# A change to a kernel

A Trainium2 kernel in raw Bass. Each change is traced through the code before it is run; then its result is given, and at the end why.

## The inputs

From the reference program:

~~~python
D_MODEL = 1024
BATCH = 1
SEQ = 1024
DEPTH = 1
MIX_W = D_MODEL
M_HEADS = 4
M_HEAD_DIM = MIX_W // (2 * M_HEADS)
M_W = M_HEADS * M_HEAD_DIM
M_CHUNK = 128
CONV_K = 5
N_GATE = 4 * M_HEADS
A_HEADS = 4
A_V_DIM = (MIX_W - M_W) // A_HEADS
A_NOPE = A_V_DIM
A_ROPE = A_NOPE // 2
A_W = A_HEADS * A_V_DIM
Q_LORA = 3 * D_MODEL // 8
KV_LORA = D_MODEL // 4
ROPE_BASE = 10000.0
Q_BLOCK = 128
N_GROUPS = 4
EXP_PER_GROUP = 8
N_EXPERTS = N_GROUPS * EXP_PER_GROUP
TOP_K = 2
D_EXPERT = D_MODEL // 2
MOE_BLOCK = 128
POS_OFFSET_MAX = 1024
LN_EPS = 1e-5
RMS_EPS = 1e-6
IN_SIZES = (M_W, M_W, M_W, M_W, N_GATE, Q_LORA, KV_LORA, A_ROPE)
N_IN = 4 * M_W + N_GATE + Q_LORA + KV_LORA + A_ROPE
kernel_name = 'hymba_mlstm_mla_hmoe_deepnorm_encoder'
_drawn_inputs = setup_inputs
def setup_inputs(seed: int = 0) -> dict:
    key = jax.random.key(seed)
    ks = iter(jax.random.split(key, 48))
    f32 = jnp.float32
    L, D = DEPTH, D_MODEL
    beta = (8.0 * DEPTH) ** -0.25
    def nrm(shape, scale):
        return scale * jax.random.normal(next(ks), shape, f32)
    x = nrm((BATCH, SEQ, D), 1.0)
    c = nrm((BATCH, D), 1.0)
    positions = (jnp.arange(SEQ, dtype=jnp.int32)[None, :]
                 + jax.random.randint(next(ks), (BATCH, 1), 0, POS_OFFSET_MAX, dtype=jnp.int32))
    fb = jnp.linspace(3.0, 6.0, M_HEADS, dtype=f32)
    zb = jnp.zeros((M_HEADS,), f32)
    gate_base = jnp.stack([zb, fb, zb, fb])
    return {
        'x': x,
        'c': c,
        'positions': positions,
        'w_ada': nrm((L, D, 6 * D), 0.5 * D ** -0.5),
        'b_ada': nrm((L, 6 * D), 0.02),
        'w_in': nrm((L, D, N_IN), D ** -0.5),
        'conv_w': nrm((L, CONV_K, 2 * M_W), CONV_K ** -0.5),
        'conv_b': nrm((L, 2 * M_W), 0.02),
        'gate_b': gate_base[None] + nrm((L, 4, M_HEADS), 0.1),
        'mh_norm_g': 1.0 + nrm((L, M_W), 0.02),
        'q_norm_g': 1.0 + nrm((L, Q_LORA), 0.02),
        'kv_norm_g': 1.0 + nrm((L, KV_LORA), 0.02),
        'w_uq': nrm((L, Q_LORA, A_HEADS * (A_NOPE + A_ROPE)), Q_LORA ** -0.5),
        'w_ukv': nrm((L, KV_LORA, A_HEADS * (A_NOPE + A_V_DIM)), KV_LORA ** -0.5),
        'attn_norm_g': 1.0 + nrm((L, A_W), 0.02),
        'w_out': nrm((L, MIX_W, D), beta * MIX_W ** -0.5),
        'ln1_g': 1.0 + nrm((L, D), 0.02),
        'ln1_b': nrm((L, D), 0.02),
        'w_rg': nrm((L, D, N_GROUPS), D ** -0.5),
        'b_rg': nrm((L, N_GROUPS), 0.01),
        'w_re': nrm((L, D, N_EXPERTS), D ** -0.5),
        'b_re': nrm((L, N_EXPERTS), 0.01),
        'w_gate': nrm((L, N_EXPERTS, D, D_EXPERT), D ** -0.5),
        'w_up': nrm((L, N_EXPERTS, D, D_EXPERT), D ** -0.5),
        'w_down': nrm((L, N_EXPERTS, D_EXPERT, D), beta * D_EXPERT ** -0.5),
        'ln2_g': 1.0 + nrm((L, D), 0.02),
        'ln2_b': nrm((L, D), 0.02),
    }
def setup_inputs(seed=0):
    import zlib
    import numpy as np
    out = dict(_drawn_inputs(seed))
    spreads = {}
    factors = {'conv_b': 8.0,
     'mh_norm_g': 22.0,
     'q_norm_g': 8.0,
     'kv_norm_g': 4.097,
     'attn_norm_g': 14.253,
     'b_rg': 8.0,
     'b_re': 5.828,
     'ln2_g': 7.73,
     'ln2_b': 7.83}
    for name, (base, spread) in spreads.items():
        noise = np.random.default_rng([zlib.crc32(name.encode()), seed]).standard_normal(out[name].shape)
        drawn = base * np.exp(spread * noise) if base else spread * noise
        out[name] = jnp.asarray(drawn.astype(out[name].dtype))
    for name, factor in factors.items():
        out[name] = (out[name] * factor).astype(out[name].dtype)
    return out
~~~

## The kernel

This version passes the check below. Parts that the changes do not touch are left out, as marked.

~~~python
from contextlib import ExitStack, contextmanager
import numpy as np
import concourse.bass as bass
from concourse import mybir
F32 = mybir.dt.float32
I32 = mybir.dt.int32
ALU = mybir.AluOpType
ACT = mybir.ActivationFunctionType
AX = mybir.AxisListType.X
P = 128
D = 1024
T = 1024
TT = T // P
KD = D // P
H = 4
HD = 128
QL, KVL, RO = 384, 256, 64
# ... lines 18 to 25 left out
ASCALE = (HD + RO) ** -0.5
BIG = 1e30
EARLY = 2 * D // 512
# ... lines 29 to 36 left out
PC = 256
# ... lines 38 to 67 left out
        self.eng, self.sem, self.n, self.off = eng, sem, 0, 0
    def link(self, ins):
        ins.then_inc(self.sem, 1)
        self.n += 1
        self.eng.wait_ge(self.sem, self.off + self.n if self.n else self.off)
# ... lines 73 to 88 left out
class Kernel:
    def __init__(self, nc, ins, out):
        self.nc, self.i, self.out = nc, ins, out
        self.ctx = ExitStack()
        self.live = []
        self.scratch_dram()
    def sb(self, name, shape, dt=F32, ctx=None):
        return (ctx or self.ctx).enter_context(self.nc.sbuf_tensor(name, shape, dt))
    def sem(self, name):
        self.live.append(self.nc.alloc_semaphore(name=name))
        return self.live[-1]
# ... lines 100 to 113 left out
            self.ps = self.ctx.enter_context(nc.psum_tensor("ps", [P, 8, 512], F32))
# ... lines 115 to 153 left out
    def c(self, at, n=P, parts=P):
        return self.cst[0:parts, at:at + n]
    def keep_clocked(self, bank, n):
        for _ in range(n):
            self.nc.tensor.matmul(self.ps[:, bank, :], self.c(C_ID), self.cst[:, 0:512], start=True, stop=True)
    def project_tokens(self):
        nc, ps, cst, mod = self.nc, self.ps, self.cst, self.mod
# ... lines 161 to 170 left out
        s_v, s_one, s_zr = self.sem("proj_dve"), self.sem("ones_col"), self.sem("zero_row_ready")
# ... lines 172 to 182 left out
        with ExitStack() as x, nc.Block() as block:
# ... lines 184 to 195 left out
            ident = self.c(C_ID)
            SH, SC = 0, 1
# ... lines 198 to 222 left out
            def _(dve):
                ch = Chain(dve, s_v)
                def normed(t):
# ... lines 226 to 236 left out
                    nc.vector.tensor_scalar(xn[:, j], xs[:, j], mv[:, 0:1], ve[:, 1:2], ALU.subtract, ALU.mult).then_inc(s_xn, 1)
                    dve.wait_ge(s_xn, t + 1)
                def turned(t):
                    dve.wait_ge(s_tr, t + 1)
                    nc.vector.tensor_copy(self.uT[:, 4:KD, t * P:(t + 1) * P], ps[:, 2 * t + 1, :].rearrange("p (k t) -> p k t", k=4)).then_inc(s_ud, 1)
# ... lines 242 to 255 left out
                def values(t, n, bank):
                    dve.wait_ge(s_g[0], n)
                    nc.vector.tensor_copy(self.vaug[:, t, :, 0:HD], ps[:, bank, :].rearrange("p (h d) -> p h d", h=H)).then_inc(s_e[0], 1)
# ... lines 259 to 291 left out
            def _(act):
# ... lines 293 to 298 left out
                def partial(i):
# ... lines 300 to 303 left out
                    nc.scalar.copy(part[:, i % 2, 0:n], ps[:, 7, 0:n]).then_inc(s_part, 1)
                def std(t):
                    act.wait_ge(s_var, t + 1)
                    nc.scalar.activation(ve[:, 1:2], ve[:, 0:1], ACT.Sqrt).then_inc(s_std, 1)
                def turned(t):
                    act.wait_ge(s_tr, t + 1)
                    nc.scalar.copy(self.uT[:, 0:4, t * P:(t + 1) * P], ps[:, 2 * t, :].rearrange("p (k t) -> p k t", k=4)).then_inc(s_ua, 1)
                def modulated(t):
                    act.wait_ge(s_tr, t + 1)
                    for k in range(4):
                        op = nc.scalar.activation(self.uT[:, k, t * P:(t + 1) * P], ps[:, 0, k * P:(k + 1) * P], ACT.Identity,
                                                  bias=modc[:, SH, k:k + 1], scale=modc[:, SC, k:k + 1])
# ... lines 316 to 319 left out
                def latents(t):
                    act.wait_ge(s_g[3], t + 1)
                    nc.scalar.copy(self.ckv[:, t, :], ps[:, 5, 0:256])
                    nc.scalar.copy(self.kr[:, t, :], ps[:, 5, 256:320]).then_inc(s_e[3], 1)
                def first_latents(t):
                    at = first_at[t][3][1]
                    nc.scalar.copy(self.ckv[:, t, CKV2:KVL], ps[:, 5, at:at + KVL - CKV2])
                    nc.scalar.copy(self.kr[:, t, :], ps[:, 5, at + KVL - CKV2:at + 208]).then_inc(s_e[3], 1)
# ... lines 328 to 354 left out
            def _(pe):
# ... lines 356 to 370 left out
                def turn(t, bank):
                    pe.wait_ge(s_xn, t + 1)
                    for k in range(KD):
                        mm = nc.tensor.transpose(ps[:, bank + k // 4, (k % 4) * P:(k % 4 + 1) * P], xn[:, t % 2, k * P:(k + 1) * P], ident)
                    mm.then_inc(s_tr, 1)
# ... lines 376 to 432 left out
    def project_channels(self, up):
        nc, ps = self.nc, self.ps
# ... lines 435 to 439 left out
        s_cw, s_v, s_pad = self.sem("conv_w_loaded"), self.sem("conv_dve"), self.sem("conv_pad")
# ... lines 441 to 461 left out
        with ExitStack() as x, nc.Block() as block:
# ... lines 463 to 487 left out
            ang, kk, tmp = rest[:, 0], rest[:, 1:3], rest[:, 3]
# ... lines 489 to 492 left out
            def _(sp):
# ... lines 494 to 525 left out
                for d in range(2):
                    at = d * (TT - 1) * P
                    sp.dma_start(self.mb0[:, d], self.md[d][:, at:at + P].partition_broadcast(P)).then_inc(self.s_mb[d][0], 16)
# ... lines 529 to 536 left out
            def _(pe):
                m_ = nc.tensor
# ... lines 539 to 560 left out
                m_.transpose(ps[0:64, 5, 0:P], ahc[:].rearrange("p d h c -> p (d h c)"), self.c(C_ID)).then_inc(s_at, 1)
# ... lines 562 to 564 left out
                m_.transpose(ps[:, 6, 0:64], mT[:], self.cst[0:64, C_ID:C_ID + 64]).then_inc(s_mc, 1)
# ... lines 566 to 573 left out
            def _(act):
# ... lines 575 to 578 left out
                a.activation(flat(nf[:]), flat(nf[:]), ACT.Exp).then_inc(s_e, 1)
                act.wait_ge(s_e, 1)
                a.activation(flat(nf[:]), flat(nf[:]), ACT.Ln, bias=1.0).then_inc(s_l, 1)
# ... lines 582 to 586 left out
                for c in range(7):
# ... lines 588 to 591 left out
                    a.copy(raw[:, j, 2:T + 2], ps[:, 2 * j:2 * j + 2, :].rearrange("p a b -> p (a b)")).then_inc(s_raw[j], 1)
# ... lines 593 to 596 left out
                a.copy(raw[:, 1, 2:T // 2 + 2], ps[:, 2, :]).then_inc(s_lraw, 1)
                act.wait_ge(s_mb, 1)
                a.activation(flat(self.emm[:]), flat(mcol[:, 0]), ACT.Exp, scale=-1.0).then_inc(s_fin, 1)
                act.wait_ge(s_f, 1)
                a.activation(flat(self.wg[:]), flat(self.wg[:]), ACT.Exp).then_inc(s_fin, 1)
                a.activation(flat(self.dec[:]), flat(self.dec[:]), ACT.Exp).then_inc(s_fin, 1)
                act.wait_ge(s_lmm, 2)
                a.copy(raw[:, 1, T // 2 + 2:T + 2], ps[:, 3, :]).then_inc(s_lraw, 1)
# ... lines 605 to 608 left out
            def _(dve):
# ... lines 610 to 612 left out
                v.memset(raw[:, :, T + 2:T + 4], 0.0).then_inc(s_pad, 1)
# ... lines 614 to 634 left out
                v.scalar_tensor_tensor(out=flat(lf[:]), in0=f, scalar=0.0, in1=flat(nf[:]), op0=ALU.min, op1=ALU.subtract).then_inc(s_lf, 1)
# ... lines 636 to 643 left out
                x1, x2, sn, cs = self.kr[:, :, 0:32], self.kr[:, :, 32:64], self.tab[:, 0], self.tab[:, 1]
# ... lines 645 to 682 left out
                def turned():
                    dve.wait_ge(s_at, 1)
                    v.tensor_copy(aT[:, 0:P], ps[0:64, 5, 0:P]).then_inc(s_atc, 1)
                    v.tensor_copy(aT[:, P:P + 1], ps[0:64, 5, P:P + 1]).then_inc(s_atc, 1)
# ... lines 687 to 695 left out
                def factors():
# ... lines 697 to 701 left out
                    for d in range(2):
                        ch.link(v.tensor_tensor(self.wg[:, d], self.acol[:, d], mend[:, d, 1], ALU.subtract))
                        op = v.tensor_tensor(self.dec[:, d], self.mext[:, d, 1:TT + 1, :], mend[:, d, 1], ALU.subtract)
# ... lines 705 to 711 left out
                turned()
# ... lines 713 to 721 left out
    def mlstm(self, up):
        nc, ps = self.nc, self.ps
        N = ("mm", "w", "a", "sc", "kt", "p", "kw", "q", "o", "cm", "h", "cn")
        S = {n: [self.sem(f"ml_{n}{d}") for d in range(2)] for n in N}
        s_mb = self.s_mb
        s_v, s_c0 = self.sem("ml_dve"), self.sem("ml_state0")
# ... lines 728 to 738 left out
        with ExitStack() as x, nc.Block() as block:
            sb = lambda n, s: self.sb(n, s, ctx=x)
            mb1, w, ab, p, q, kw = (sb(n, [P, 2, H, P]) for n in ("m_spread_odd", "W", "ab", "pT", "qs", "kw"))
# ... lines 742 to 751 left out
            cols = lambda i, d: slice(chunk(i, d) * P, (chunk(i, d) + 1) * P)
            @block.sync
            def _(sp):
                def modulation(n):
                    if n > 1:
                        sp.wait_ge(s_lp, n - 1)
                    at = EARLY * 512 + n * PC
                    sp.dma_start(w_late[n % 2], w_ada[:, :, at:at + PC]).then_inc(s_lw[n % 2], 16)
# ... lines 760 to 764 left out
                def bias(r):
                    at = EARLY * 512 + r * D
                    sp.dma_start(late_rows[r], self.i["b_ada"][at:at + D].partition_broadcast(P)).then_inc(s_lb[r], 16)
                maxima(*HALVES[2])
                maxima(*HALVES[3])
                bias(0)
# ... lines 771 to 773 left out
                for k in range(len(HALVES) - 2):
# ... lines 775 to 777 left out
                    if k % 4 == 1 and k // 4 < 3:
                        bias(k // 4 + 1)
# ... lines 780 to 785 left out
            def _(act):
                a = nc.scalar
                def decays(i, d):
# ... lines 789 to 792 left out
                    for h in range(H):
                        op = a.activation(ab[:, d, h, :], mb[i % 2][:, d, h, :], ACT.Exp, bias=self.mext[:, d, c + 1, h:h + 1], scale=-1.0)
                    op.then_inc(S["a"][d], 1)
                    act.wait_ge(S["mm"][d], i + 1)
                    for h in range(H):
                        op = a.activation(w[:, d, h, :], w[:, d, h, :], ACT.Exp, bias=self.acol[:, d, c, h:h + 1], scale=-1.0)
# ... lines 799 to 808 left out
                def kept(i, d):
# ... lines 810 to 812 left out
                    a.copy(self.hdir[:, 1 - d, chunk(i, d), :], ps[:, d, :]).then_inc(s_keep[d], 1)
# ... lines 814 to 819 left out
                for k in range(len(HALVES)):
# ... lines 821 to 825 left out
                    a.copy(part[:], ps[:, 7, 0:PC]).then_inc(s_lpc, 1)
# ... lines 827 to 830 left out
                    if k == len(HALVES) - 4:
                        a.copy(tn[:, QL + KVL:].rearrange("p (a b c) -> p a b c", a=1, b=2), self.kr2[:, 0:1]).then_inc(s_kr, 1)
# ... lines 833 to 839 left out
            def _(pe):
                t = nc.tensor
                def scores(i, d):
                    if i >= TT // 2:
                        return
                    if i > 0:
                        pe.wait_ge(S["p"][d], i)
                        pe.wait_ge(s_keep[d], i)
                    for h in range(H):
                        m = t.matmul(ps[:, d, h * P:(h + 1) * P], self.qkT[:, 4 + h, cols(i, d)], self.qkT[:, h, cols(i, d)], start=True, stop=True)
                    m.then_inc(S["sc"][d], 1)
# ... lines 851 to 906 left out
                scores(0, 0)
                key_turns(0, 0)
                scores(0, 1)
# ... lines 910 to 912 left out
                for k, (i, d) in enumerate(HALVES):
# ... lines 914 to 919 left out
                    if k + 2 < len(HALVES):
                        scores(*HALVES[k + 2])
# ... lines 922 to 924 left out
            def _(dve):
                v = nc.vector
                ch = Chain(dve, s_v)
# ... lines 928 to 989 left out
                                        ALU.mult).then_inc(s_n, 1)
                    rows(i, d)
                    state(i, d)
                    if k + 2 < len(HALVES):
                        weighted(*HALVES[k + 2])
# ... lines 995 to 1000 stand in the diff
        nc, ps = self.nc, self.ps
        s_w, s_wkv, s_gg, s_v = self.sem("w_uq_loaded"), self.s_wkv, self.s_gg, self.sem("lat_dve")
        s_n, s_kr, s_tr, s_cT = self.s_lat
        s_tre = self.sem("krT_copied")
        s_qn, s_kn, s_qr, s_va = (self.sem(n) for n in ("qn_product", "kn_product", "qr_product", "va_product"))
        s_qne, s_kne, s_qrot, s_vae, s_qrt, s_qrte = (self.sem(n) for n in ("qn_copied", "kn_copied", "qr_rotated", "va_copied", "qr_transposed", "qrT_copied"))
        self.qnT = self.sb("qnT", [P, TT + 1, H, P], ctx=at)
        self.qrT = self.sb("qrT", [P, TT + 1, 2, P], ctx=at)
        self.knT = self.sb("knT", [P, H, T], ctx=at)
        self.krT = self.sb("krT", [P, T], ctx=at)
        self.va = self.sb("va", [P, TT, H * HD], ctx=at)
        s_cen, s_sq, s_var, s_std = (self.sem(n) for n in ("mln_centred", "mln_squared", "mln_var", "mln_std"))
        NL = QL // P + KVL // P
        with ExitStack() as x, nc.Block() as block:
            wq = self.sb("w_uq", [P, QL // P, H * (HD + RO)], ctx=x)[:]
            wkv = self.wkv
            sq = self.sb("mln_sq", [P, H, HD], ctx=x)[:]
            sm = self.sb("mln_sum", [P, 2, H], ctx=x)
            by_head = lambda ap: ap.rearrange("p (h e) -> p h e", h=H)
# ... lines 1020 to 1028 stand in the diff
                sp.dma_start(wq, self.i["w_uq"].rearrange("(k p) n -> p k n", p=P)).then_inc(s_w, 16)
            @block.gpsimd
            def _(pool):
                nc.gpsimd.memset(self.qnT[:, TT:TT + 1], 0.0)
                nc.gpsimd.memset(self.qrT[:, TT:TT + 1], 0.0)
            @block.vector
            def _(dve):
                v = nc.vector
                ch = Chain(dve, s_v)
                for s in (s_kne, s_qrot):
                    dve.sem_inc(s, 1)
                def norm(t):
                    dve.wait_ge(s_tr, t)
                    ch.link(v.tensor_tensor(tn[:, 0:QL].unsqueeze(1), self.cq[:, bass.ds(t, 1), :],
                                            self.rlat[:, 0, bass.ds(t, 1)].unsqueeze(2).to_broadcast([P, 1, QL]), ALU.mult))
                    v.tensor_tensor(tn[:, QL:QL + KVL].unsqueeze(1), self.ckv[:, bass.ds(t, 1), :],
                                    self.rlat[:, 1, bass.ds(t, 1)].unsqueeze(2).to_broadcast([P, 1, KVL]), ALU.mult).then_inc(s_n, 1)
                def rotate(t):
# ... lines 1047 to 1063 stand in the diff
                    ch.link(v.tensor_scalar_mul(sm[:, 0], sm[:, 0], 1.0 / HD))
                    v.tensor_tensor(hf(t), hf(t), bc(sm[:, 0]), ALU.subtract).then_inc(s_cen, 1)
                    dve.wait_ge(s_cen, t + 1)
                def variance(t):
                    dve.wait_ge(s_sq, t + 1)
                    ch.link(v.tensor_reduce(sm[:, 1], sq, AX, ALU.add))
# ... lines 1070 to 1078 left out
                for t in range(TT):
                    if t > 0 and t + 1 < TT:
                        norm(t + 1)
                    gated(t)
                    if t + 1 < TT:
                        centred(t + 1)
# ... lines 1085 to 1090 stand in the diff
                for s in (s_qne, s_vae, s_tre, s_qrte):
                    act.sem_inc(s, 1)
                def key_tile(t):
                    act.wait_ge(s_tr, t)
                    a.copy(tn[:, QL + KVL:].rearrange("p (a b c) -> p a b c", a=1, b=2), self.kr2[:, bass.ds(t, 1)]).then_inc(s_kr, 1)
                def turned(t, j):
                    act.wait_ge(s_tr, t + 1)
                    for l in range(NL):
                        op = a.mul(cT[j][:, l, :], ps[:, l // 4, (l % 4) * P:(l % 4 + 1) * P], gg[:, l:l + 1])
# ... lines 1100 to 1111 stand in the diff
                        act.wait_ge(s_var, t)
                    a.activation(sq, hf(t), ACT.Square).then_inc(s_sq, 1)
                def std(t):
                    act.wait_ge(s_var, t + 1)
                    a.activation(sm[:, 1], sm[:, 1], ACT.Sqrt).then_inc(s_std, 1)
                a.copy(self.krT[:, 0:P], ps[:, NL // 4, (NL % 4) * P:(NL % 4 + 1) * P]).then_inc(s_tre, 1)
# ... lines 1118 to 1132 stand in the diff
                ident = self.c(C_ID)
                pe.sem_inc(s_qrt, 1)
                nq = QL // P
                def turn(t):
                    pe.wait_ge(s_n, t + 1)
                    pe.wait_ge(s_kr, t + 1)
                    pe.wait_ge(s_tre, t + 1)
                    for j in range(NL + 1):
                        m = m_.transpose(ps[:, j // 4, (j % 4) * P:(j % 4 + 1) * P], tn[:, j * P:(j + 1) * P], ident)
                    m.then_inc(s_tr, 1)
                def products1(t, j):
                    pe.wait_ge(s_cT, t + 1)
                    pe.wait_ge(s_wkv, 16)
                    pe.wait_ge(s_kne, t + 1)
                    for h in range(H):
                        for k in range(KVL // P):
                            m = m_.matmul(ps[:, 3, h * P:(h + 1) * P], wkv[:, k, h * 256:h * 256 + P], cT[j][:, nq + k, :],
                                          start=k == 0, stop=k == KVL // P - 1)
                    m.then_inc(s_kn, 1)
                    pe.wait_ge(s_vae, t + 1)
                    for k in range(KVL // P):
                        m = m_.matmul(ps[:, 5, :], cT[j][:, nq + k, :], wkv[:, k, :].rearrange("p (h e) -> p h e", h=H)[:, :, HD:],
                                      start=k == 0, stop=k == KVL // P - 1)
                    m.then_inc(s_va, 1)
                    pe.wait_ge(s_w, 16)
                    pe.wait_ge(s_qrot, t + 1)
                    for k in range(nq):
                        m = m_.matmul(ps[:, 4, 0:H * RO], cT[j][:, k, :], wq[:, k, :].rearrange("p (h e) -> p h e", h=H)[:, :, HD:],
# ... lines 1161 to 1195 stand in the diff
                sp.dma_start(self.wo[:], self.i["w_out"].rearrange("(k p) n -> p k n", p=P)).then_inc(self.s_wo, 16)
# ... lines 1197 to 1213 stand in the diff
                    m.then_inc(s_t, 1)
                def out(n, h):
                    j = h % 2
                    pe.wait_ge(s_oe, n + 1)
# ... lines 1218 to 1226 stand in the diff
                        pe.wait_ge(s_p, n + 1)
                        turn(0)
# ... lines 1229 to 1235 stand in the diff
                        out(n, 2 * g)
                        pe.wait_ge(s_ta, n + 2)
                        out(n + 1, 2 * g + 1)
# ... lines 1239 to 1250 stand in the diff
                        a.copy(pT[:, 0, 4:8, :], ps[:, 5, :].rearrange("p (k t) -> p k t", k=4)).then_inc(s_ta, 1)
                    else:
                        a.copy(pT[:, 1].rearrange("p k t -> p (k t)"), ps[:, 4:6, :].rearrange("p a b -> p (a b)")).then_inc(s_ta, 1)
# ... lines 1254 to 1275 stand in the diff
                def out(n, t, h):
                    j = h % 2
# ... lines 1278 to 1286 stand in the diff
                        n = t * H + 2 * g
                        turned(n)
                        dve.wait_ge(s_oe, n + 2)
# ... lines 1290 to 1297 stand in the diff
    def output_projection(self):
        nc, ps, mod = self.nc, self.ps, self.mod
        s_x, s_w, s_ag, s_row, s_v, s_osq, s_oms, s_ostd, s_oan = (self.sem(n) for n in (
            "x_all_loaded", "w_router_loaded", "attn_g_loaded", "ln1_rows_loaded", "op_dve", "oa_squared", "oa_var", "oa_std", "oa_normed"))
        s_ht, s_hT, s_y, s_ye = (self.sem(n) for n in ("h_half_turned", "hT_half_ready", "y_half_product", "y_half_read"))
        s_v1, s_s1, s_v2, s_s2, s_u, s_ut, s_uT, s_l, s_le = (self.sem(n) for n in (
# ... lines 1304 to 1307 left out
        with ExitStack() as x, nc.Block() as block:
            sb = lambda n, s: self.sb(n, s, ctx=x)
            x1 = sb("x1", [P, TT, D])
# ... lines 1311 to 1326 left out
            def _(sp):
                sp.dma_start(ag[:], self.i["attn_norm_g"].partition_broadcast(P)).then_inc(s_ag, 16)
                sp.dma_start(x1[:], self.i["x"].rearrange("(t p) d -> p t d", p=P)).then_inc(s_x, 16)
# ... lines 1330 to 1336 left out
                for t in range(TT):
                    sp.wait_ge(s_x1, t + 1)
                    sp.dma_start(x1_t[t], x1[:, t, :]).then_inc(s_x1st, 16)
# ... lines 1340 to 1346 left out
            def _(act):
                a = nc.scalar
                def squared(t):
                    if t > 0:
                        act.wait_ge(s_osq, t)
                    a.activation(sqh[:], self.oa[:, t, :], ACT.Square, accum_out=ro[:, t:t + 1]).then_inc(s_osq, 1)
                def turned(t):
                    for half in range(2):
                        act.wait_ge(s_ht, 2 * t + half + 1)
                        if t > 1:
                            act.wait_ge(s_y, 2 * (t - 1))
                        a.copy(hT[:, t % 2, 4 * half:4 * half + 4, :].rearrange("p k t -> p (k t)"), ps[:, half, :]).then_inc(s_hT, 1)
# ... lines 1359 to 1364 left out
                def u2_turned(t):
                    for half in range(2):
# ... lines 1367 to 1369 left out
                        a.copy(uT[:, 4 * half:4 * half + 4].rearrange("p k t -> p (k t)"), ps[:, 4 + half, :]).then_inc(s_uT, 1)
                def logits(t):
                    act.wait_ge(s_l, t + 1)
                    a.copy(self.lg[:, t, :], ps[:, 6, 0:NG + E]).then_inc(s_le, 1)
                squared(0)
                act.wait_ge(s_oms, 1)
                a.activation(ro[:, 0:1], ro[:, 0:1], ACT.Sqrt).then_inc(s_ostd, 1)
                turned(0)
                for t in range(1, TT):
                    squared(t)
                act.wait_ge(s_oms, 2)
                a.activation(ro[:, 1:TT], ro[:, 1:TT], ACT.Sqrt).then_inc(s_ostd, 1)
                for t in range(TT):
                    if t + 1 < TT:
                        turned(t + 1)
# ... lines 1385 to 1394 left out
            def _(pe):
                m_ = nc.tensor
                ident = self.c(C_ID)
                def turn(t):
                    for half, rows in enumerate((self.hm, self.oa)):
                        if half:
                            if t == 0:
                                self.keep_clocked(7, 4)
                            pe.wait_ge(s_oan, t + 1)
                        if t > 0:
                            pe.wait_ge(s_hT, 2 * (t - 1) + half + 1)
                        for k in range(4):
                            m = m_.transpose(ps[:, half, k * P:(k + 1) * P], rows[:, t, k * P:(k + 1) * P], ident)
                        m.then_inc(s_ht, 1)
                def products(t, half):
                    if t > 0:
                        pe.wait_ge(s_ye, 2 * (t - 1) + half + 1)
                    for k in range(KD):
                        if half == 0 and k % 4 == 0:
                            pe.wait_ge(s_hT, 2 * t + k // 4 + 1)
                        m = m_.matmul(ps[:, 2 + half, :], hT[:, t % 2, k, :], wo[:, k, half * 512:half * 512 + 512], start=k == 0, stop=k == KD - 1)
                    m.then_inc(s_y, 1)
                def u2_turn(t):
                    for half in range(2):
# ... lines 1419 to 1421 left out
                        for k in range(4 * half, 4 * half + 4):
                            m = m_.transpose(ps[:, 4 + half, (k % 4) * P:(k % 4 + 1) * P], u2[:, t % 2, k * P:(k + 1) * P], ident)
                        m.then_inc(s_ut, 1)
                def logits(t):
# ... lines 1426 to 1429 left out
                    for k in range(KD):
                        if k % 4 == 0:
                            pe.wait_ge(s_uT, 2 * t + k // 4 + 1)
                        m = m_.matmul(ps[:, 6, 0:NG + E], uT[:, k, :], wr[:, k, :], start=k == 0, stop=k == KD - 1)
                    m.then_inc(s_l, 1)
                turn(0)
                pe.wait_ge(self.s_wo, 16)
                for t in range(TT):
                    products(t, 0)
                    if t + 1 < TT:
                        turn(t + 1)
# ... lines 1441 to 1446 left out
                self.keep_clocked(7, 8)
# ... lines 1448 to 1450 left out
            def _(dve):
                v = nc.vector
                ch = Chain(dve, s_v)
# ... lines 1454 to 1469 left out
                def gained(src, gain):
                    ch.link(v.scalar_tensor_tensor(out=z[:], in0=src, scalar=mv[:, 0:1], in1=gain, op0=ALU.subtract, op1=ALU.mult))
# ... lines 1472 to 1474 left out
                for t in range(TT):
                    for half in range(2):
                        cs = slice(half * 512, half * 512 + 512)
                        dve.wait_ge(s_y, 2 * t + half + 1)
                        v.tensor_tensor(z[:, cs], ps[:, 2 + half, :], mod[:, 2, cs], ALU.mult).then_inc(s_ye, 1)
                        dve.wait_ge(s_ye, 2 * t + half + 1)
                        ch.link(v.scalar_tensor_tensor(out=z[:, cs], in0=x1[:, t, cs], scalar=ALPHA, in1=z[:, cs], op0=ALU.mult, op1=ALU.add))
                        ch.link(v.bn_stats(st[:, half, :], z[:, cs]))
# ... lines 1483 to 1486 left out
                    v.scalar_tensor_tensor(out=x1[:, t, :], in0=z[:], scalar=ve[:, 0, 1:2], in1=b1[:], op0=ALU.mult, op1=ALU.add).then_inc(s_x1, 1)
                    dve.wait_ge(s_x1, t + 1)
                    for half in range(2):
                        ch.link(v.bn_stats(st[:, half, :], x1[:, t, half * 512:half * 512 + 512]))
                    factors(1, s_v2, s_s2, t)
                    gained(x1[:, t, :], mod[:, 4, :])
# ... lines 1493 to 1495 left out
                    for half in range(2):
                        ks = slice(4 * half, 4 * half + 4)
# ... lines 1498 to 1500 left out
    def experts(self):
        nc, ps, ctx = self.nc, self.ps, self.ctx
        s_v, s_d, s_e, s_d2, s_e2, s_A, s_rank, s_cols, s_rows, s_tbl = (self.sem(n) for n in (
# ... lines 1504 to 1523 left out
        s_cv, s_var, s_std, s_o, s_st = (self.sem(n) for n in ("cb_dve", "varC", "stdC", "out_ready", "out_stored"))
# ... lines 1525 to 1527 left out
        with ExitStack() as x, nc.Block() as block:
# ... lines 1529 to 1572 left out
            x1 = wg[:].rearrange("p a k f -> p (a k f)").rearrange("p (t d) -> p t d", t=TT)
# ... lines 1574 to 1580 left out
            entry = lambda eng, row, b, hi: eng.value_load(tbl[0:1, row, bass.ds(b, 1)], min_val=0, max_val=hi)
            @block.sync
            def _(sp):
# ... lines 1584 to 1587 left out
                for j, (src, dst) in enumerate(((wg_d, wg), (wu_d, wu), (wd_d, wd))):
                    sp.dma_start(dst[:, 1], src[bass.ds(first, 1)].rearrange("a p k f -> p (a k) f")).then_inc(s_w[j], 16)
                sp.wait_ge(s_tbl, 7)
                n = count(sp)
                with turns(sp, n) as b:
# ... lines 1593 to 1595 left out
                    sp.dma_start(lwg[:], wg_d[bass.ds(le, 1)].rearrange("a p k f -> p (a k) f")).then_inc(s_lgu, 16)
                    sp.dma_start(lwu[:], wu_d[bass.ds(le, 1)].rearrange("a p k f -> p (a k) f")).then_inc(s_lgu, 16)
                    sp.wait_ge(s_lY, b + 1)
                    sp.dma_start(lwd[:], wd_d[bass.ds(le, 1)].rearrange("a p k f -> p (a k) f")).then_inc(s_ld, 16)
                    new = entry(sp, 3, b, 1)
                    with sp.If(new > 0):
# ... lines 1602 to 1604 left out
                        for j, (src, dst) in enumerate(((wg_d, wg), (wu_d, wu), (wd_d, wd))):
# ... lines 1606 to 1608 left out
                            sp.dma_start(dst[:, bass.ds(buf, 1)].rearrange("p a k f -> p (a k) f"),
                                         src[bass.ds(e, 1)].rearrange("a p k f -> p (a k) f")).then_inc(s_w[j], 16)
                sp.wait_ge(s_G, n + 1)
                for t in range(TT):
                    sp.dma_start(x1[:, t], self.x1d[t * P:(t + 1) * P, :]).then_inc(s_x1[t], 16)
# ... lines 1614 to 1617 left out
                for t in range(TT):
                    sp.wait_ge(s_o, t + 1)
# ... lines 1620 to 1670 left out
            def _(pe):
                m_ = nc.tensor
                ident = self.c(C_ID)
                def turn():
                    for k in range(KD):
                        m = m_.transpose(ps[:, k // 4, (k % 4) * P:(k % 4 + 1) * P], xg[:, k * P:(k + 1) * P], ident)
                    m.then_inc(s_xt, 1)
# ... lines 1678 to 1684 left out
                m_.matmul(ps[:, 1, 0:TT * E], self.c(C_ONE), Af, start=True, stop=True).then_inc(s_rank, 1)
# ... lines 1686 to 1797 left out
            def _(act):
                a = nc.scalar
                ident = self.c(C_ID)
                a.mul(al[:], ident, ALPHA).then_inc(s_al, 1)
                act.wait_ge(s_d, 1)
                a.activation(gx[:, 1], gx[:, 1], ACT.Exp).then_inc(s_e, 1)
                act.wait_ge(s_d2, 1)
                a.activation(eg[:], eg[:], ACT.Exp).then_inc(s_e2, 1)
# ... lines 1806 to 1809 left out
                a.copy(xT[:].rearrange("p k t -> p (k t)"), ps[:, 0:2, :].rearrange("p a b -> p (a b)")).then_inc(s_xT, 1)
                act.wait_ge(s_lxt, 1)
                a.copy(xlT[:].rearrange("p k t -> p (k t)"), ps[:, 7, 0:KD * LC]).then_inc(s_lxT, 1)
                with turns(act, n) as b:
# ... lines 1814 to 1817 left out
                    a.copy(xT[:].rearrange("p k t -> p (k t)"), ps[:, 0:2, :].rearrange("p a b -> p (a b)")).then_inc(s_xT, 1)
# ... lines 1819 to 1822 left out
                    a.copy(xlT[:].rearrange("p k t -> p (k t)"), ps[:, 0, 0:KD * LC]).then_inc(s_lxT, 1)
                def diagonals(t):
                    if t > 1:
                        act.wait_ge(s_sum, t - 1)
                    for k in range(2):
                        a.mul(dg[:, t % 2, k, :], ident, self.wts[:, k, t:t + 1]).then_inc(s_dg, 1)
# ... lines 1829 to 1835 left out
            def _(dve):
# ... lines 1837 to 1849 left out
                v.tensor_tensor(gx[:, 1], g4, b3(gm[:], NG), ALU.subtract).then_inc(s_d, 1)
# ... lines 1851 to 1862 left out
                v.tensor_tensor(eg[:], mk[:, 1], mk[:, 0], ALU.subtract).then_inc(s_d2, 1)
# ... lines 1864 to 1938 left out
                for at, j in ((0, 0), (6, 1), (1, 2), (3, 3), (2, 4)):
                    v.tensor_copy(tbl[:, at], row(j)).then_inc(s_tbl, 1)
# ... lines 1941 to 1969 left out
                for t in range(TT):
# ... lines 1971 to 1977 left out
                    v.scalar_tensor_tensor(out=z[:, t], in0=rows, scalar=mv[:, 0:1], in1=self.g2[:], op0=ALU.subtract, op1=ALU.mult).then_inc(s_read, 1)
# ... lines 1979 to 1981 left out
                    v.scalar_tensor_tensor(out=z[:, t], in0=z[:, t], scalar=ve[:, j, 1:2], in1=self.b2[:], op0=ALU.mult, op1=ALU.add).then_inc(s_o, 1)
# ... lines 1983 to 1999 left out
~~~

## The check

Each version is built for the chip and then run in the instruction-level simulator with its race detector on. The run must end, and the outputs must be finite and agree with the reference within bounds. A version can fail by a data race, a semaphore race, a deadlock, NaN or inf, wrong values, a read of memory that it has not written, or a refusal by the build. The simulator fills memory that was never written with NaN and refuses most reads of bytes that still belong to an earlier tile. The race detector takes semaphore waits and drains, with what follows from them, as order. Queue order serves between TensorE's matmuls and transposes, except in the row-tile case below; on another engine it does not order a compute instruction's write after an earlier compute instruction's read, whatever the distance. It also counts as data races, when nothing orders them, two engines on one PSUM bank and 32-partition quadrant, reads included; two matmuls from different row tiles of one tiling mode into one bank and quadrant; and two Pool instructions in which different Q7 cores both read or both write the same 16 partitions, the cores being counted from each operand's start partition. A wait on an engine's compute instruction covers its earlier compute instructions. Most reads of SBUF or PSUM bytes last written under another tensor's name are refused, padding included.

## Change 1, to the kernel above

~~~diff
--- before.py
+++ after.py
@@ -995,6 +995,10 @@
                 modulated(len(HALVES) - 1)
     def attention(self):
         with ExitStack() as at:
+            self.qs, self.qrs = self.sb("qs_tile", [P, H, P], ctx=at), self.sb("qrs_tile", [P, 2, P], ctx=at)
+            self.pb = self.sb("probs", [P, 2, T], ctx=at)
+            self.mx, self.nm, self.rs = (self.sb(n, [P, 2], ctx=at) for n in ("mx", "nm", "rs"))
+            self.s_q, self.s_S, self.s_nm, self.s_p = (self.sem(n) for n in ("q_tile", "pair_scores", "neg_max", "probs"))
             self.latent_projections(at)
             self.attend()
     def latent_projections(self, at):
@@ -1020,9 +1024,11 @@
             hf, hb, hm = (lambda t: by_head(self.hdir[:, 0, t, :])), (lambda t: by_head(self.hdir[:, 1, t, :])), (lambda t: by_head(self.hm[:, t, :]))
             bc = lambda ap: ap.unsqueeze(2).to_broadcast([P, H, HD])
             gg = self.lat_g
+            qn_bank = lambda t: {TT - 2: 7, TT - 1: 5}.get(t, 2)
             tn = self.lat_tile
             cT = [self.latT0, self.sb("latT_odd", [P, NL, P], ctx=x)]
-            qr = self.sb("qr_tile", [P, H, RO], ctx=x)
+            qr = self.sb("qr_tile", [P, 2, H, RO], ctx=x)
+            qr_of = lambda t: qr[:, t % 2]
             tmp = self.sb("qr_tmp", [P, H, 32], ctx=x)
             @block.sync
             def _(sp):
@@ -1047,17 +1053,18 @@
                     dve.wait_ge(s_kn, t + 1)
                     v.tensor_copy(self.knT[:, :, bass.ds(t * P, P)], ps[:, 3, :].rearrange("p (h t) -> p h t", h=H)).then_inc(s_kne, 1)
                     dve.wait_ge(s_qr, t + 1)
-                    dve.wait_ge(s_qrt, t + 1)
+                    if t > 1:
+                        dve.wait_ge(s_qrt, t)
                     pq = ps[:, 4, 0:H * RO].rearrange("p (h e) -> p h e", h=H)
                     x1, x2 = pq[:, :, 0:32], pq[:, :, 32:64]
                     sn = self.tab[:, 0, bass.ds(t, 1), :].to_broadcast([P, H, 32])
                     cs = self.tab[:, 1, bass.ds(t, 1), :].to_broadcast([P, H, 32])
-                    ch.link(v.tensor_tensor(qr[:, :, 0:32], x1, cs, ALU.mult))
+                    ch.link(v.tensor_tensor(qr_of(t)[:, :, 0:32], x1, cs, ALU.mult))
                     ch.link(v.tensor_tensor(tmp[:], x2, sn, ALU.mult))
-                    ch.link(v.tensor_tensor(qr[:, :, 0:32], qr[:, :, 0:32], tmp[:], ALU.subtract))
-                    ch.link(v.tensor_tensor(qr[:, :, 32:64], x2, cs, ALU.mult))
+                    ch.link(v.tensor_tensor(qr_of(t)[:, :, 0:32], qr_of(t)[:, :, 0:32], tmp[:], ALU.subtract))
+                    ch.link(v.tensor_tensor(qr_of(t)[:, :, 32:64], x2, cs, ALU.mult))
                     ch.link(v.tensor_tensor(tmp[:], x1, sn, ALU.mult))
-                    v.tensor_tensor(qr[:, :, 32:64], qr[:, :, 32:64], tmp[:], ALU.add).then_inc(s_qrot, 1)
+                    v.tensor_tensor(qr_of(t)[:, :, 32:64], qr_of(t)[:, :, 32:64], tmp[:], ALU.add).then_inc(s_qrot, 1)
                 def centred(t):
                     ch.link(v.tensor_tensor(hf(t), hf(t), hb(t), ALU.add))
                     ch.link(v.tensor_reduce(sm[:, 0], hf(t), AX, ALU.add))
@@ -1085,6 +1092,9 @@
                     rotate(t)
                     if t + 1 < TT:
                         variance(t + 1)
+                dve.wait_ge(self.s_S, 1)
+                self.maximum(ch, 0)
+                self.maximum(ch, 1)
             @block.scalar
             def _(act):
                 a = nc.scalar
@@ -1100,12 +1110,17 @@
                     op.then_inc(s_cT, 1)
                     a.copy(self.krT[:, bass.ds(t * P, P)], ps[:, NL // 4, (NL % 4) * P:(NL % 4 + 1) * P]).then_inc(s_tre, 1)
                 def copies(t):
+                    values(t)
+                    queries(t)
+                def values(t):
                     act.wait_ge(s_va, t + 1)
                     a.copy(self.va[:, bass.ds(t, 1), :], ps[:, 5, :].rearrange("p (a n) -> p a n", a=1)).then_inc(s_vae, 1)
+                def queries(t):
                     act.wait_ge(s_qn, t + 1)
-                    a.copy(self.qnT[:, bass.ds(t, 1)], ps[:, 2, :].rearrange("p (a h t) -> p a h t", a=1, h=H)).then_inc(s_qne, 1)
+                    a.copy(self.qnT[:, bass.ds(t, 1)], ps[:, qn_bank(t), :].rearrange("p (a h t) -> p a h t", a=1, h=H)).then_inc(s_qne, 1)
                     act.wait_ge(s_qrt, t + 2)
-                    a.copy(self.qrT[:, bass.ds(t, 1)], ps[:, 6, 0:2 * P].rearrange("p (a b t) -> p a b t", a=1, b=2)).then_inc(s_qrte, 1)
+                    at = (t == TT - 1) * 2 * P
+                    a.copy(self.qrT[:, bass.ds(t, 1)], ps[:, 6, at:at + 2 * P].rearrange("p (a b t) -> p a b t", a=1, b=2)).then_inc(s_qrte, 1)
                 def squared(t):
                     act.wait_ge(s_cen, t + 1)
                     if t > 0:
@@ -1118,15 +1133,26 @@
                 key_tile(1)
                 squared(0)
                 std(0)
-                for t in range(TT):
-                    if t + 1 < TT:
-                        if t > 0:
-                            key_tile(t + 1)
-                        turned(t + 1, (t + 1) % 2)
-                        squared(t + 1)
-                    copies(t)
-                    if t + 1 < TT:
-                        std(t + 1)
+                for t in range(TT - 1):
+                    if t > 0:
+                        key_tile(t + 1)
+                    turned(t + 1, (t + 1) % 2)
+                    squared(t + 1)
+                    if t < TT - 2:
+                        copies(t)
+                    else:
+                        values(t)
+                    std(t + 1)
+                    if t == 0:
+                        act.wait_ge(s_qne, 2)
+                        act.wait_ge(s_qrte, 2)
+                        a.copy(self.qs[:], self.qnT[:, 0])
+                        a.copy(self.qrs[:], self.qrT[:, 0]).then_inc(self.s_q, 1)
+                values(TT - 1)
+                self.exponent(act, 0, 0)
+                self.exponent(act, 1, 1)
+                queries(TT - 2)
+                queries(TT - 1)
             @block.tensor
             def _(pe):
                 m_ = nc.tensor
@@ -1161,35 +1187,63 @@
                                       start=k == 0, stop=k == nq - 1)
                     m.then_inc(s_qr, 1)
                 def products2(t, j):
-                    pe.wait_ge(s_qne, t + 1)
+                    if t < TT - 1:
+                        pe.wait_ge(s_qne, t + 1)
+                    else:
+                        pe.wait_ge(s_vae, TT + 1)
                     for h in range(H):
                         for k in range(nq):
-                            m = m_.matmul(ps[:, 2, h * P:(h + 1) * P], wq[:, k, h * 192:h * 192 + P], cT[j][:, k, :],
+                            m = m_.matmul(ps[:, qn_bank(t), h * P:(h + 1) * P], wq[:, k, h * 192:h * 192 + P], cT[j][:, k, :],
                                           start=k == 0, stop=k == nq - 1)
                     m.then_inc(s_qn, 1)
                     pe.wait_ge(s_qrot, t + 2)
-                    pe.wait_ge(s_qrte, t + 1)
+                    pe.wait_ge(s_qrte, t + 1 if t < TT - 1 else t)
+                    at = (t == TT - 1) * 2 * P
                     for pair in range(2):
-                        m = m_.transpose(ps[:, 6, pair * P:(pair + 1) * P], qr[:, 2 * pair:2 * pair + 2, :].rearrange("p h e -> p (h e)"), ident)
+                        m = m_.transpose(ps[:, 6, at + pair * P:at + (pair + 1) * P], qr_of(t)[:, 2 * pair:2 * pair + 2, :].rearrange("p h e -> p (h e)"), ident)
                     m.then_inc(s_qrt, 1)
-                for t in range(TT):
+                for t in range(TT - 2):
                     products1(t, t % 2)
-                    if t + 1 < TT:
-                        turn(t + 1)
+                    turn(t + 1)
                     products2(t, t % 2)
+                products1(TT - 2, 0)
+                turn(TT - 1)
+                products1(TT - 1, 1)
+                pe.wait_ge(s_kne, TT + 1)
+                pe.wait_ge(s_tre, TT)
+                pe.wait_ge(s_qne, TT - 1)
+                pe.wait_ge(self.s_q, 1)
+                self.pair_scores(0)
+                products2(TT - 2, 0)
+                products2(TT - 1, 1)
                 self.keep_clocked(7, 1)
+    def pair_scores(self, g):
+        ps, m_ = self.ps, self.nc.tensor
+        for j in range(2):
+            for half in range(2):
+                sl = slice(half * 512, half * 512 + 512)
+                m_.matmul(ps[:, 2 * j + half, :], self.qs[:, 2 * g + j, :], self.knT[:, 2 * g + j, sl], start=True, stop=False)
+        for half in range(2):
+            sl = slice(half * 512, half * 512 + 512)
+            for j in range(2):
+                lo = RO * j
+                m = m_.matmul(ps[:, 2 * j + half, :], self.qrs[lo:lo + RO, g, :], self.krT[lo:lo + RO, sl], start=False, stop=True)
+        m.then_inc(self.s_S, 1)
+    def maximum(self, ch, j):
+        v = self.nc.vector
+        ch.link(v.tensor_reduce(self.mx[:, j:j + 1], self.ps[:, 2 * j:2 * j + 2, :].rearrange("p a b -> p (a b)"), AX, ALU.max))
+        v.tensor_scalar_mul(self.nm[:, j:j + 1], self.mx[:, j:j + 1], -ASCALE).then_inc(self.s_nm, 1)
+    def exponent(self, act, n, j):
+        act.wait_ge(self.s_nm, n + 1)
+        self.nc.scalar.activation(self.pb[:, j, :], self.ps[:, 2 * j:2 * j + 2, :].rearrange("p a b -> p (a b)"), ACT.Exp,
+                                  bias=self.nm[:, j:j + 1], scale=ASCALE, accum_out=self.rs[:, j:j + 1]).then_inc(self.s_p, 1)
     def attend(self):
         nc, ps = self.nc, self.ps
-        s_q, s_S, s_nm, s_p, s_t, s_td, s_ta, s_o, s_oe, s_v = (self.sem(n) for n in (
-            "q_tile", "pair_scores", "neg_max", "probs", "probs_turned", "pT_dve", "pT_act", "attn_out", "attn_copied", "att_dve"))
+        s_q, s_S, s_nm, s_p = self.s_q, self.s_S, self.s_nm, self.s_p
+        s_t, s_td, s_ta, s_o, s_oe, s_v = (self.sem(n) for n in ("probs_turned", "pT_dve", "pT_act", "attn_out", "attn_copied", "att_dve"))
         with ExitStack() as x, nc.Block() as block:
-            qs = self.sb("qs_tile", [P, H, P], ctx=x)
-            qrs = self.sb("qrs_tile", [P, 2, P], ctx=x)
-            pb = self.sb("probs", [P, 2, T], ctx=x)
+            qs, qrs, pb, nm, rs = self.qs, self.qrs, self.pb, self.nm, self.rs
             pT = self.sb("probsT", [P, 2, TT, P], ctx=x)
-            mx = self.sb("mx", [P, 2], ctx=x)
-            nm = self.sb("nm", [P, 2], ctx=x)
-            rs = self.sb("rs", [P, 2], ctx=x)
             ri = self.sb("ri", [P, 2], ctx=x)
             @block.sync
             def _(sp):
@@ -1197,17 +1251,6 @@
             @block.tensor
             def _(pe):
                 m_ = nc.tensor
-                def scores(g):
-                    for j in range(2):
-                        for half in range(2):
-                            sl = slice(half * 512, half * 512 + 512)
-                            m_.matmul(ps[:, 2 * j + half, :], qs[:, 2 * g + j, :], self.knT[:, 2 * g + j, sl], start=True, stop=False)
-                    for half in range(2):
-                        sl = slice(half * 512, half * 512 + 512)
-                        for j in range(2):
-                            lo = RO * j
-                            m = m_.matmul(ps[:, 2 * j + half, :], qrs[lo:lo + RO, g, :], self.krT[lo:lo + RO, sl], start=False, stop=True)
-                    m.then_inc(s_S, 1)
                 def turn(j):
                     for k in range(TT):
                         m = m_.transpose(ps[:, 4 + k // 4, (k % 4) * P:(k % 4 + 1) * P], pb[:, j, k * P:(k + 1) * P], self.c(C_ID))
@@ -1218,9 +1261,6 @@
                     for k in range(TT):
                         m = m_.matmul(ps[:, 6 + j, 0:HD], pT[:, j, k, :], self.va[:, k, h * HD:(h + 1) * HD], start=k == 0, stop=k == TT - 1)
                     m.then_inc(s_o, 1)
-                pe.wait_ge(s_q, 1)
-                scores(0)
-                self.keep_clocked(6, 2)
                 with pe.Fori(0, TT) as t:
                     for g in range(2):
                         n = t * H + 2 * g
@@ -1229,7 +1269,7 @@
                         if g == 1:
                             pe.wait_ge(s_q, t + 2)
                         pe.wait_ge(s_p, n + 2)
-                        scores(1 - g)
+                        self.pair_scores(1 - g)
                         pe.wait_ge(s_td, t * 2 + g + 1)
                         pe.wait_ge(s_ta, n + 1)
                         turn(1)
@@ -1239,12 +1279,6 @@
             @block.scalar
             def _(act):
                 a = nc.scalar
-                a.copy(qs[:], self.qnT[:, 0])
-                a.copy(qrs[:], self.qrT[:, 0]).then_inc(s_q, 1)
-                def exponent(n, j):
-                    act.wait_ge(s_nm, n + 1)
-                    a.activation(pb[:, j, :], ps[:, 2 * j:2 * j + 2, :].rearrange("p a b -> p (a b)"), ACT.Exp,
-                                 bias=nm[:, j:j + 1], scale=ASCALE, accum_out=rs[:, j:j + 1]).then_inc(s_p, 1)
                 def turned(n, j):
                     act.wait_ge(s_t, n + 1)
                     if j == 0:
@@ -1254,22 +1288,19 @@
                 with act.Fori(0, TT) as t:
                     for g in range(2):
                         n = t * H + 2 * g
-                        exponent(n, 0)
-                        exponent(n + 1, 1)
                         turned(n, 0)
                         if g == 0:
                             act.wait_ge(s_S, t * 2 + 2)
                             a.copy(qs[:], self.qnT[:, bass.ds(t + 1, 1)].rearrange("p a h t -> p (a h) t"))
                             a.copy(qrs[:], self.qrT[:, bass.ds(t + 1, 1)].rearrange("p a h t -> p (a h) t")).then_inc(s_q, 1)
                         turned(n + 1, 1)
+                        self.exponent(act, n + 2, 0)
+                        self.exponent(act, n + 3, 1)
             @block.vector
             def _(dve):
                 v = nc.vector
                 ch = Chain(dve, s_v)
                 dve.sem_inc(s_oe, 2)
-                def maximum(j):
-                    ch.link(v.tensor_reduce(mx[:, j:j + 1], ps[:, 2 * j:2 * j + 2, :].rearrange("p a b -> p (a b)"), AX, ALU.max))
-                    v.tensor_scalar_mul(nm[:, j:j + 1], mx[:, j:j + 1], -ASCALE).then_inc(s_nm, 1)
                 def turned(n):
                     dve.wait_ge(s_t, n + 1)
                     v.tensor_copy(pT[:, 0, 0:4, :], ps[:, 4, :].rearrange("p (k t) -> p k t", k=4)).then_inc(s_td, 1)
@@ -1278,9 +1309,6 @@
                     dve.wait_ge(s_o, n + 1)
                     v.tensor_scalar(self.oa[:, bass.ds(t, 1), h * HD:(h + 1) * HD], ps[:, 6 + j, 0:HD].unsqueeze(1), ri[:, j:j + 1], None,
                                     ALU.mult).then_inc(s_oe, 1)
-                dve.wait_ge(s_S, 1)
-                maximum(0)
-                maximum(1)
                 with dve.Fori(0, TT) as t:
                     ch.enter(t, 3 * 2)
                     for g in range(2):
@@ -1290,8 +1318,8 @@
                         dve.wait_ge(s_p, n + 2)
                         ch.link(v.reciprocal(ri[:], rs[:]))
                         dve.wait_ge(s_S, t * 2 + g + 2)
-                        maximum(0)
-                        maximum(1)
+                        self.maximum(ch, 0)
+                        self.maximum(ch, 1)
                         out(n, t, 2 * g)
                         out(n + 1, t, 2 * g + 1)
                     ch.leave(TT)
~~~

### Trace

1. The diff, hunk by hunk.
 - `attention`: `qs_tile`, `qrs_tile`, `probs`, `mx`, `nm`, `rs` and semaphores `s_q, s_S, s_nm, s_p` move to the outer scope.
 - `latent_projections` setup: `qn_bank` maps tile 6 to bank 7, tile 7 to bank 5 and the rest to bank 2; `qr` gets two slots.
 - DVE `rotate`: the wait on `s_qrt` becomes `t`, for t > 1; writes go to `qr_of(t)`.
 - DVE tail: wait `s_S` 1, then two `maximum` calls over banks 0-3.
 - ACT: `copies` splits into `values` (bank 5) and `queries` (`qn_bank(t)`, bank 6); tile 7 uses columns 256:512 of bank 6.
 - ACT main: `queries(6)` and `queries(7)` move behind the two exponents; the `qs`/`qrs` copies happen at t = 0.
 - PE: `products2` gets new banks and waits; `products1(7)` and `pair_scores(0)` run before `products2(6)` and `products2(7)`; `self.keep_clocked(7, 1)` stays last.
 - `attend`: first scores, maxima and exponents removed; the ACT exponents run one pair ahead, at the end of each trip.

2. Names and first writers. `qs` and `qrs` are written by ACT at t = 0, after `act.wait_ge(s_qne, 2)` and `act.wait_ge(s_qrte, 2)`. Each starts at 1 by `sem_inc`, and `queries(0)` brings it to 2. PE reads them behind `pe.wait_ge(self.s_q, 1)`. `pb`, `nm`, `rs` and `mx` are each written before a read, under the same tensor in both blocks. The moved buffers already existed in `attend`, and the second `qr` slot adds 1 KiB per partition. The total cannot be formed from the printed lines.

3. `qr` with two slots. `rotate(t)` overwrites the slot that `products2(t-2)` read. `s_qrt` starts at 1, so after `products2(t-2)` it is t. For t = 2 the wait is 2, for t = 5 it is 5, and for t = 7 it is 7, which is `products2(5)`. Tiles 0 and 1 have no earlier reader of their slot. The wait `s_qrt >= t` closes this, and it also lets `rotate(6)` and `rotate(7)` run before `products2(6)`.

4. Can the new PE order deadlock? `turn(7)` needs `s_tre` 8, met by `turned(6)`, and `s_n` and `s_kr` 8, from `norm(7)` and `key_tile(7)`; both wait only for `s_tr` 7. `products1(7)` needs `s_kne` 8 (`rotate(6)`), `s_vae` 8 (`values(6)`) and `s_qrot` 8 (`rotate(6)`). `rotate(6)` needs `s_kn` and `s_qr` 7 and `s_qrt` 6, all earlier. `values(6)` needs `s_va` 7 from `products1(6)`. ACT in trip 6 no longer waits for `queries(6)`. No cycle appears.

5. `pair_scores(0)` and `pe.wait_ge(s_tre, TT)`. `s_tre` is 1 from `sem_inc`, 2 after tile 0, and 9 after tile 7, so 8 covers only tile 6. Is the read of `krT` tile 7, or the overwrite of bank 1, unordered? `products1(7)` waited for `s_vae` 8, which is `values(6)`. ACT issues that after the `krT` copy of `turned(7)`, and a wait on an engine's compute instruction covers its earlier compute instructions. So tile 7 is ordered despite the loose count. `knT` and bank 3 are closed by `s_kne` 9 (`rotate(7)`), and bank 2 by `s_qne` 7 (`queries(5)`).

6. The scores and their readers. DVE reads banks 0-3 after `s_S` 1. `exponent(act, 0, 0)` waits `s_nm` 1 and reads banks 0-1 while `maximum(ch, 1)` reads banks 2-3, which are different banks. Meanwhile PE uses banks 7, 5 and 6. No overlap arises among these.

7. `products2(6)`: its wait is `s_qne` 7 and its output is bank 7. No earlier access to bank 7 stands in the printed part of this block. It then waits `s_qrot` 8 and `s_qrte` 7 (1 plus `queries(0)` to `queries(5)`). It transposes into bank 6, columns 0:256, and raises `s_qrt` to 8. Its reader is `queries(6)`, which waits `s_qn` 7 and `s_qrt` 8.

8. `products2(7)`: `pe.wait_ge(s_vae, TT + 1)` is 9, met by `values(7)`, so bank 5 is free. Next come `s_qrot` 9 and `pe.wait_ge(s_qrte, t + 1 if t < TT - 1 else t)`, which is 7. Value 7 is `queries(5)`. The transposes write `ps[:, 6, 256:512]`, all 128 partitions. Is anything holding them behind, or ahead of, the ACT read `ps[:, 6, 0:256]` in `queries(6)`? ACT waits `s_qrt` 8, which `products2(6)` supplies, so the read may start before the tile 7 transposes. PE waits for nothing that `queries(6)` raises: `s_qrte` 8 would be needed. The columns are disjoint, but bank and quadrants are the same. The Trainium skill's PSUM page says that a TensorE write and another engine's read on one bank and quadrant collide even at disjoint columns. This pair is unordered, a PSUM bank race.

9. After `products2(7)` stands `self.keep_clocked(7, 1)`, a matmul with `start=True` over all 512 columns of bank 7. `queries(6)` reads `ps[:, qn_bank(6), :]`, which is `ps[:, 7, :]`. PE's waits between `products2(6)` and this matmul are `s_vae` 9, `s_qrot` 9 and `s_qrte` 7. ACT raises `s_vae` 9 in `values(7)`, before the exponents and before `queries(6)`. None covers the read. The overwrite of live query products is therefore unordered with their copy. If PE gets there first, `qnT` tile 6 also becomes constants times identity. This second pair touches the very same bytes.

10. Does ACT's lateness save either pair? ACT reaches `queries(6)` only after two exponents that wait for `s_nm`, so it is delayed, but a delay on ACT adds no wait on PE. `queries(7)` waits `s_qrt` 9, which orders the read of bank 6 after the tile 7 transposes; that covers `queries(7)` alone.

11. `attend` counts. `exponent(act, n + 2, 0)` at n = 30 waits `s_nm` 33; DVE supplies 2 before and 32 inside the loop, 34 in all. PE gives `s_S` 1 + 16 = 17, and DVE's last wait is 7 * 2 + 1 + 2 = 17. `s_p` is 2 at entry, and PE's first wait is n + 1 = 1. `rs` is overwritten only after `s_nm`, which DVE raises after `v.reciprocal(ri[:], rs[:])`. `pb` is rewritten after `turned(n + 1, 1)`, which waits for the turn that read it. These close.

12. Weighing. Handover counts, slots and the loop of `attend` hold. Two accesses at the end of the projections are not ordered: the bank 6 transposes of tile 7 against the ACT read of tile 6, and `keep_clocked(7, 1)` against the ACT read of bank 7. Both lack an order on every schedule. Wrong `qnT` values could follow, but the race detector should meet the unordered bank access first. The forecast is a data race in PSUM.

Verdict before the run: it fails with a data race (chance of passing: 3 in 100).

### Result

The version failed with a data race.

~~~text
PsumBankConflict: PSUM bank conflict (core 0): PE WRITE(ps) and the earlier Activation READ(ps) both use PSUM bank 6, partitions 0-31, and nothing orders them: the earlier instruction is Activation instruction #402 and engine PE is only synchronized with Activation instructions through #398.
Prior Instruction I-3284 : ACT TensorCopy wait:S[qr_transposed]>=8 out=[dt.float32@qrT_set+1536:[[2304, 128], [1, 256]]] in=[dt.float32@ps_set+3072:[[4096, 128], [1, 256]]]  update:S[qrT_copied]++1
Current Instruction I-3653 :  PE Matmult wait:S[qrT_copied]>=7 out=[dt.float32@ps_set+3328:[[4096, 128], [1, 128]]] in=[dt.float32@cst_set:[[1985, 128], [1, 128]], dt.float32@qr_tile_set+256:[[512, 128], [1, 128]]] start_tensor_calc=True stop_tensor_calc=True is_transpose=True tile_size=(128, 128) tile_position=(0, 0) 
~~~

## Trying a fix

Step 8 found this: the PE write is tile 7's transpose at columns 256 and up of bank 6, under `qrT_copied` >= 7, and the Activation read is `queries(6)`. A wait of 8 orders both copies of `queries(6)`, so step 9's `keep_clocked(7, 1)` is closed too.

~~~diff
--- before.py
+++ after.py
@@ -1198,5 +1198,5 @@
                     m.then_inc(s_qn, 1)
                     pe.wait_ge(s_qrot, t + 2)
-                    pe.wait_ge(s_qrte, t + 1 if t < TT - 1 else t)
+                    pe.wait_ge(s_qrte, t + 1)
                     at = (t == TT - 1) * 2 * P
                     for pair in range(2):
~~~

`s_qrte` is 8 only after `queries(6)` has read banks 7 and 6, so both pairs gain an order. No cycle forms: `queries(6)` needs `s_qn` 7 and `s_qrt` 8 from `products2(6)`, and the exponents before it need the scores, all issued before the new wait. `queries(7)` still waits for `s_qrt` 9. The scores stay early. What remains is a fault further on, in `attend`, or something in a left-out line, that the first stop hid. Chance of passing: 88 in 100.

The patched version passed the check.

The simulator run bears out that `pe.wait_ge(s_qrte, t + 1)` leaves neither pair unordered; nothing was run on a chip. The one wait covers `queries(6)`, and `keep_clocked(7, 1)` follows it. It gives up the overlap of tile 7's transposes with the two exponents and `queries(6)`, and leaves the column split without a use. Bank 4, free after `s_qrot` 9, could take the transposes instead, but `keep_clocked(7, 1)` would then need its own mend.

## Why change 1 failed

The deciding rule is in the Trainium skill's PSUM page: two engines on one bank and quadrant collide even at disjoint columns. Before the change, `products2(7)` waited for `s_qrte` 8, and the clock-keeping matmul used a bank that no copy in this block read. By that page a chip that overlaps the pair raises `PSUM_COLLISION` and the reader mostly gets wrong data, so the harm is real if timing lets them meet.

The trace in hindsight. The forecast of the trace was right, and step 8 decided it. Step 9's second pair on bank 7 also stands by the code; the failing run stopped before that matmul. The patched version keeps the call and orders it through the restored wait, so its pass does not show the second pair alone to be a fault. The failing run shows that the detector flags disjoint columns of one bank. The recount of `s_tre`, `s_qrte`, `s_S` and `s_nm` agrees. Step 2 left the SBUF total open; the build went through.

To carry over. When a change lets a producer run one tile further ahead by lowering a wait, check that the spare place is in another PSUM bank or in other 32-partition quadrants, not only in other columns, wherever another engine may still access the old place. Check too that each later write to the borrowed banks, clock-keeping matmuls included, is ordered after the delayed reader.
